# A change to a kernel

A Trainium2 kernel in Tile. Each change is traced through the code before it is run; then its result is given, and at the end why.

## The inputs

From the reference program:

~~~python
D_MODEL = 2048
BATCH = 1
SEQ = 256
DEPTH = 1
D_MIX = D_MODEL
GMLP_WIDTH = D_MIX // 2
GMLP_GROUP = 128
GMLP_HEADS = GMLP_WIDTH // GMLP_GROUP
CHUNK = 128
V_HEAD = 128
MLA_WIDTH = D_MIX - GMLP_WIDTH
MLA_HEADS = MLA_WIDTH // V_HEAD
QK_NOPE = 128
QK_ROPE = 64
Q_RANK = D_MODEL // 4
KV_RANK = D_MODEL // 8
IN_COLS = 2 * GMLP_WIDTH + Q_RANK + KV_RANK + QK_ROPE
D_FF = ((8 * D_MODEL // 3 + 255) // 256) * 256
Q_BLOCK = 128
ROPE_THETA = 10000.0
EPS = 1e-6
N_MOD = 9
kernel_name = "hybrid_gmlp_mla_macaron_adaln_encoder"
_first_inputs = setup_inputs
_narrow_inputs = setup_inputs
~~~

The reference program's inputs, by name, type and shape:

~~~text
x: float32 [1, 256, 2048]
c: float32 [1, 2048]
positions: int32 [1, 256]
w_ada: float32 [1, 2048, 18432]
b_ada: float32 [1, 18432]
ffn1_norm: float32 [1, 2048]
ffn1_w_gate: float32 [1, 2048, 5632]
ffn1_w_up: float32 [1, 2048, 5632]
ffn1_w_down: float32 [1, 5632, 2048]
mix_norm: float32 [1, 2048]
w_in: float32 [1, 2048, 2880]
gmlp_v_norm: float32 [1, 1024]
gmlp_w_s: float32 [1, 8, 128, 128]
gmlp_b_s: float32 [1, 8, 128]
q_lat_norm: float32 [1, 512]
w_uq: float32 [1, 512, 1536]
kv_lat_norm: float32 [1, 256]
w_ukv: float32 [1, 256, 2048]
q_nope_norm: float32 [1, 128]
q_rope_norm: float32 [1, 64]
k_nope_norm: float32 [1, 128]
k_rope_norm: float32 [1, 64]
out_norm_gmlp: float32 [1, 1024]
out_norm_mla: float32 [1, 1024]
w_out: float32 [1, 2048, 2048]
ffn2_norm: float32 [1, 2048]
ffn2_w_gate: float32 [1, 2048, 5632]
ffn2_w_up: float32 [1, 2048, 5632]
ffn2_w_down: float32 [1, 5632, 2048]
final_norm: float32 [1, 2048]
~~~

## The kernel

This version passes the check below.

~~~python
import math
from contextlib import ExitStack
import concourse.bass as bass
import concourse.tile as tile
from concourse import mybir
from concourse._compat import with_exitstack
F32 = mybir.dt.float32
F32R = mybir.dt.float32r
I32 = mybir.dt.int32
AF = mybir.ActivationFunctionType
ALU = mybir.AluOpType
AX = mybir.AxisListType
PSUM = bass.MemoryType.PSUM
P = 128
D = 2048
T = 256
KT = D // P
FF = 5632
NPG = 22
HALF_PG = 11
FK = 22
GROUPS = (3, 3, 3, 3, 4)
PASSES = ((0, 1), (2,), (3,))
EARLY = 4 * len(PASSES[0])
ADA_UP1 = (3,) * 11
ADA_DOWN1 = (1,) * 12 + (0,) * 4
ADA_MIX = {"ckv": (1, 1, 1, 1), "v0": (1, 1, 1, 0), "v1": (1, 1, 0, 1), "u0": (1, 1, 1, 0), "u1": (1, 1, 1, 0),
           "outA": (0, 0, 1, 1, 1, 0, 0, 0), "outM": (0,) * 8}
HEADS = 8
EPS = 1e-6
SCALE = (128 + 64) ** -0.5
SH1, SC1, G1, SH2, SC2, G2, SH3, SC3, G3 = range(9)
COLS = {}
_at = 0
for _name, _n in (
    ("b_ada", 144), ("ffn1_norm", 16), ("mix_norm", 16), ("ffn2_norm", 16), ("final_norm", 16),
    ("q_lat_norm", 4), ("kv_lat_norm", 2), ("q_nope_norm", 1), ("k_nope_norm", 1),
    ("out_norm_gmlp", 8), ("out_norm_mla", 8), ("b_s", 8), ("q_rope_norm", 64), ("k_rope_norm", 64),
    ("inv_freq", 64), ("ident", 128), ("c", 16),
):
    COLS[_name] = (_at, _n)
    _at += _n
NCST = _at
def _parts(value, bits, n):
    out = []
    for _ in range(n - 1):
        e = math.floor(math.log2(value))
        q = 2.0 ** (e - bits + 1)
        part = math.floor(value / q) * q
        out.append(part)
        value -= part
    out.append(value)
    return out
TWO_PI_PARTS = _parts(2.0 * math.pi, 11, 4)
@with_exitstack
def encoder_layer(ctx: ExitStack, tc: tile.TileContext, xT, pos, cst, vnorm, w_ada, gu1k, gu1, dn1,
                  win_a, win_b, wuq, wukv, w_sT, wout, gu2, dn2, outT, *gu1g):
    nc = tc.nc
    dve, act, pe, pool, sync = nc.vector, nc.scalar, nc.tensor, nc.gpsimd, nc.sync
    const = ctx.enter_context(tc.tile_pool(name="const", bufs=1))
    rawp = ctx.enter_context(tc.tile_pool(name="rawp", bufs=5))
    splitp = ctx.enter_context(tc.tile_pool(name="splitp", bufs=4))
    nslot = ctx.enter_context(tc.tile_pool(name="nslot", bufs=1))
    tmp = ctx.enter_context(tc.tile_pool(name="tmp", bufs=2))
    psum = ctx.enter_context(tc.tile_pool(name="psum", bufs=4, space=PSUM))
    h = const.tile([P, KT, T], F32, name="h")
    cs = const.tile([P, NCST], F32, name="cs")
    cb = const.tile([P, D], F32, name="cb")
    mods = const.tile([P, 9, KT], F32, name="mods")
    stats = const.tile([P, 192], F32, name="stats")
    ones_d = const.tile([P, 1], F32, name="ones_d")
    ones_w = const.tile([P, 1], F32, name="ones_w")
    half_m = const.tile([P, 16], F32, name="half_m")
    cosn = const.tile([P, 2, 32], F32, name="cosn")
    sinn = const.tile([P, 2, 32], F32, name="sinn")
    def col(name, a=0, b=None):
        s, n = COLS[name]
        return cs[:, s + a : s + (n if b is None else b)]
    ident = col("ident")
    b_ada = col("b_ada").rearrange("p (m d) -> p m d", m=9)
    sync.dma_start(cs, cst)
    for q in range(4):
        sync.dma_start(h[:, 4 * q : 4 * q + 4], xT[:, 4 * q : 4 * q + 4])
    pool.memset(ones_d, 1.0 / D)
    pool.memset(ones_w, 2.0 / D)
    pool.memset(half_m, -0.5)
    mark = {"stat": 0, "dve": None, "act": None}
    def stat(n):
        at = mark["stat"]
        mark["stat"] = at + n
        return stats[:, at : at + n]
    def bank(tag, name):
        return psum.tile([P, 512], F32, tag=tag, name=name)
    def mm(out, w, x, start, stop):
        return pe.matmul(out, w, x, start=start, stop=stop, skip_group_check=True)
    def mod_col(m, d, pieces=1, pinned=False):
        w = rawp.tile([P, D], F32, tag="raw", name=f"ada{m}_{d}")
        sync.dma_start(w, w_ada[m, d])
        def product():
            acc = mods[:, m, d : d + 1]
            for i in range(pieces):
                sl = slice(i * D // pieces, (i + 1) * D // pieces)
                dve.tensor_tensor_reduce(out=w[:, sl], in0=w[:, sl], in1=cb[:, sl], scale=0.5,
                                         scalar=acc if i else 0.0, op0=ALU.mult, op1=ALU.add, accum_out=acc)
        if pinned:
            with tc.issue_after(mark["dve"].ins):
                product()
        else:
            product()
    def mod_end(m, d0, d1, kind, gain=None):
        v = mods[:, m, d0:d1]
        dve.tensor_tensor(v, v, b_ada[:, m, d0:d1], op=ALU.add)
        if kind == "scale":
            dve.scalar_tensor_tensor(v, v, 1.0, col(gain, d0, d1), op0=ALU.add, op1=ALU.mult)
        elif kind == "gate":
            dve.tensor_scalar(v, v, 0.25, None, op0=ALU.mult)
    plan = []
    for m, kind, gain, d0, d1 in ((SC2, "scale", "mix_norm", 0, KT), (SH2, "shift", None, 0, KT),
                                  (G2, "plain", None, 0, KT), (SC3, "scale", "ffn2_norm", 0, EARLY),
                                  (SH3, "shift", None, 0, EARLY)):
        plan += [(m, d, (m, d0, d1, kind, gain) if d == d1 - 1 else None) for d in range(d0, d1)]
    def ada(n, pieces=1):
        for _ in range(min(n, len(plan))):
            m, d, end = plan.pop(0)
            mod_col(m, d, pieces, True)
            if end:
                mod_end(*end)
    def split(src, n=D, cut=D // 2):
        raw = rawp.tile([P, D], F32, tag="raw", name="raw")
        sync.dma_start(raw[:, :n], src)
        out = []
        for a, b in ((0, cut), (cut, n)):
            hi = splitp.tile([P, D // 2], F32R, tag="hi", name="whi")[:, : b - a]
            lo = splitp.tile([P, D // 2], F32R, tag="lo", name="wlo")[:, : b - a]
            mark["act"] = act.copy(hi, raw[:, a:b])
            mark["dve"] = dve.tensor_tensor(lo, raw[:, a:b], hi.bitcast(F32), op=ALU.subtract)
            out.append((hi, lo))
        return out
    def rstd(ss, n):
        r = stat(n)
        dve.tensor_scalar(ss, ss, EPS, None, op0=ALU.add)
        pool.tensor_tensor(r, ss, half_m[:, :n], op=ALU.pow)
        return r
    class RowNorm:
        def __init__(self, tiles):
            self.acc = tmp.tile([P, T], F32, tag="acc", name="acc")
            self.last = tiles - 1
        def add(self, d, src):
            if d == 0:
                act.activation(self.acc, src, AF.Square)
                return
            sq = tmp.tile([P, T], F32, tag="sq", name="sq")
            act.activation(sq, src, AF.Square)
            if d == self.last:
                self.sq = sq
            else:
                dve.tensor_tensor(self.acc, self.acc, sq, op=ALU.add)
        def done(self, weight):
            ps = bank("aux", "ps_ss")
            for src, first in ((self.acc, True), (self.sq, False)):
                for t in range(2):
                    mm(ps[:, t : t + 1], src[:, t * P : t * P + P], weight, first and t == 0, not first)
            return spread(ps)
    def spread(ps):
        ss = stat(2)
        dve.tensor_scalar(ss, ps[:, 0:2], EPS, None, op0=ALU.add)
        r = stat(2)
        pool.tensor_tensor(r, ss, half_m[:, :2], op=ALU.pow)
        rb = bank("aux", "ps_rb")
        for t in range(2):
            pe.transpose(rb[:, t * P : t * P + P], r[:, t : t + 1].to_broadcast([P, P]), ident)
        return rb[:, :T]
    def new_n():
        return (nslot.tile([P, KT, T], F32R, tag="nh", name="nh"), nslot.tile([P, KT, T], F32R, tag="nl", name="nl"))
    def make_n(n, rb, d, sh, gs):
        nr = tmp.tile([P, T], F32, tag="nr", name="nr")
        s = mods[:, sh, d : d + 1]
        hi, lo = n[0][:, d], n[1][:, d]
        dve.scalar_tensor_tensor(nr, h[:, d], mods[:, gs, d : d + 1], rb, op0=ALU.mult, op1=ALU.mult)
        act.activation(hi, nr, AF.Identity, bias=s)
        dve.scalar_tensor_tensor(lo, nr, s, hi.bitcast(F32), op0=ALU.add, op1=ALU.subtract)
    def acc_of(banks, f):
        return banks[f // 2][:, (f % 2) * T : (f % 2) * T + T]
    def gu_chunk(w, banks, n, kt0, nk, first, last):
        kts = [range(kt0, kt0 + (nk + 1) // 2), range(kt0 + (nk + 1) // 2, kt0 + nk)]
        for (whi, wlo), ks in zip(w, kts):
            hi, lo = (x.rearrange("p (k f c) -> p k f c", k=len(ks), f=4) for x in (whi, wlo))
            for k, kt in enumerate(ks):
                for f in range(4):
                    o = acc_of(banks, f)
                    mm(o, hi[:, k, f], n[0][:, kt], first and kt == kt0 and f % 2 == 0, False)
                    mm(o, hi[:, k, f], n[1][:, kt], False, False)
            for k, kt in enumerate(ks):
                for f in range(4):
                    mm(acc_of(banks, f), lo[:, k, f], n[0][:, kt], False, last and kt == kt0 + nk - 1)
    def swiglu(ftmp, src, slot):
        g, u = src[:, :T], src[:, T:]
        th = ftmp.tile([P, T], F32, tag="th", name="th")
        s = ftmp.tile([P, T], F32, tag="sg", name="sg")
        a = ftmp.tile([P, T], F32, tag="a", name="a")
        act.activation(th, g, AF.Tanh, scale=0.5)
        dve.scalar_tensor_tensor(s, th, 1.0, g, op0=ALU.add, op1=ALU.mult)
        dve.tensor_tensor(a, s, u, op=ALU.mult)
        act.copy(slot[:, 0], a)
        dve.tensor_tensor(slot[:, 1], a, slot[:, 0].bitcast(F32), op=ALU.subtract)
    def ffn(gu, dn, n, gate, ada_pg, ada_dn, lead, groups, prep, norm, before_down=None):
        with tc.tile_pool(name="actp", bufs=1) as actp, tc.tile_pool(name="ftmp", bufs=2) as ftmp:
            def tag(pg):
                return "acc" if pg % 2 == 0 else "aux"
            def finish(pg, banks, slots):
                for j in range(2):
                    f = pg * 2 + j
                    slot = actp.tile([P, 2, T], F32R, tag=f"a{f % FK}", name=f"s{f}")
                    swiglu(ftmp, banks[j], slot)
                    slots.append(slot)
            def keep_part(part, pg, banks):
                for j in range(2):
                    f = pg * 2 + j
                    part[f] = actp.tile([P, 512], F32, tag=f"a{f % FK}", name=f"p{f}")
                    act.copy(part[f], banks[j])
            def take_part(part, pg, banks):
                for j in range(2):
                    act.copy(banks[j], part[pg * 2 + j])
            def in_passes(slots):
                part = {}
                for kgs in PASSES:
                    for pg in range(HALF_PG):
                        banks = [bank(tag(pg), "gu") for _ in range(2)]
                        for kg in kgs:
                            prep(kg, pg)
                            w = split(gu[pg, kg])
                            if kg and kg == kgs[0]:
                                take_part(part, pg, banks)
                            gu_chunk(w, banks, n, kg * 4, 4, kg == 0, kg == 3)
                        if kgs[-1] == 3:
                            finish(pg, banks, slots)
                        else:
                            keep_part(part, pg, banks)
            def grouped(slots):
                part = {}
                banks = [bank(tag(pg), "gu") for pg in range(4) for _ in range(2)]
                for kt in range(GROUPS[0]):
                    scale_n = prep(0, kt)
                    w = split(lead[kt])
                    scale_n()
                    for half in range(2):
                        hi, lo = (x.rearrange("p (f c) -> p f c", f=8) for x in w[half])
                        for f in range(8):
                            o = acc_of(banks, half * 8 + f)
                            mm(o, hi[:, f], n[0][:, kt], kt == 0 and f % 2 == 0, False)
                            mm(o, hi[:, f], n[1][:, kt], False, False)
                        for f in range(8):
                            mm(acc_of(banks, half * 8 + f), lo[:, f], n[0][:, kt], False, kt == GROUPS[0] - 1)
                todo = []
                kt0 = 0
                for kg, nk in enumerate(GROUPS):
                    cuts = [0, nk] if nk <= 4 else [0, (nk + 1) // 2, nk]
                    for pg in range(0 if kg else 4, HALF_PG):
                        todo += [(kg, kt0, pg, a, b) for a, b in zip(cuts, cuts[1:])]
                    kt0 += nk
                def load(kg, kt0, pg, a, b):
                    if a == 0:
                        prep(kg, pg)
                    return split(groups[kg][pg][:, a * 512 : b * 512], (b - a) * 512, (b - a + 1) // 2 * 512)
                w = load(*todo[0])
                for pg in range(4):
                    keep_part(part, pg, banks[2 * pg : 2 * pg + 2])
                for i, (kg, kt0, pg, a, b) in enumerate(todo):
                    if a == 0:
                        banks = [bank(tag(pg), "gu") for _ in range(2)]
                        if kg:
                            take_part(part, pg, banks)
                    gu_chunk(w, banks, n, kt0 + a, b - a, kg == 0 and a == 0, b == GROUPS[kg])
                    if i + 1 < len(todo):
                        w = load(*todo[i + 1])
                    if b == GROUPS[kg]:
                        if kg < len(GROUPS) - 1:
                            keep_part(part, pg, banks)
                        else:
                            finish(pg, banks, slots)
            for half in range(2):
                pgs = range(half * HALF_PG, half * HALF_PG + HALF_PG)
                slots = []
                if half == 0:
                    (grouped if lead is not None else in_passes)(slots)
                else:
                    for i, pg in enumerate(pgs):
                        banks = [bank(tag(pg), "gu") for _ in range(2)]
                        for kg in range(4):
                            w = split(gu[pg - (HALF_PG if lead is not None else 0), kg])
                            if kg < ada_pg[half][i]:
                                ada(1)
                            gu_chunk(w, banks, n, kg * 4, 4, kg == 0, kg == 3)
                        finish(pg, banks, slots)
                for d in range(KT):
                    if half == 0 and before_down:
                        before_down(d)
                    o = bank("acc" if d % 2 else "aux", "dn")[:, :T]
                    for c2 in range(2):
                        w = split(dn[half, d, c2], 11 * P, 6 * P)
                        if c2 < ada_dn[half][d]:
                            ada(1)
                        for part_, k0 in ((0, 0), (1, 6)):
                            hi, lo = (x.rearrange("p (k c) -> p k c", c=P) for x in w[part_])
                            ks = range(6 if part_ == 0 else 5)
                            for k in ks:
                                a = slots[c2 * 11 + k0 + k]
                                mm(o, hi[:, k], a[:, 0], c2 == 0 and part_ == 0 and k == 0, False)
                                mm(o, hi[:, k], a[:, 1], False, False)
                            for k in ks:
                                mm(o, lo[:, k], slots[c2 * 11 + k0 + k][:, 0], False, c2 == 1 and k0 + k == 10)
                    dve.scalar_tensor_tensor(h[:, d], o, mods[:, gate, d : d + 1], h[:, d], op0=ALU.mult, op1=ALU.add)
                    if half == 1:
                        norm.add(d, h[:, d])
    with tc.tile_pool(name="ctmp", bufs=2) as ctmp:
        c = col("c")
        th = ctmp.tile([P, KT], F32, bufs=1, name="thc")
        act.activation(th, c, AF.Tanh, scale=0.5)
        dve.scalar_tensor_tensor(th, th, 1.0, c, op0=ALU.add, op1=ALU.mult)
        for q in range(4):
            ps = bank("acc", "ps_c")
            for k in range(4):
                kt = 4 * q + k
                mm(ps[:, k * P : k * P + P], th[:, kt : kt + 1].to_broadcast([P, P]), ident, True, True)
            act.copy(cb[:, 512 * q : 512 * q + 512], ps)
        acc = ctmp.tile([P, 4, T], F32, bufs=1, name="accx")
        for q in range(4):
            sq = acc if q == 0 else ctmp.tile([P, 4, T], F32, tag="sqx", name="sqx")
            act.activation(sq.rearrange("p a b -> p (a b)"), h[:, 4 * q : 4 * q + 4].rearrange("p a b -> p (a b)"),
                           AF.Square)
            if q:
                dve.tensor_tensor(acc, acc, sq, op=ALU.add)
        dve.tensor_tensor(acc[:, 0:2], acc[:, 0:2], acc[:, 2:4], op=ALU.add)
        ps = bank("aux", "ps_x")
        for t in range(2):
            for k in range(2):
                mm(ps[:, t : t + 1], acc[:, k, t * P : t * P + P], ones_d, k == 0, k == 1)
        rb = spread(ps)
    def rotary_tables(tmp):
        pi = const.tile([P, 2], I32, name="pi")
        pf = stat(2)
        sync.dma_start(pi, pos)
        dve.tensor_copy(pf, pi)
        ang, kk, kh, rc = (tmp[:, 0, 64 * i : 64 * i + 64].rearrange("p (t f) -> p t f", t=2) for i in range(4))
        invf = col("inv_freq").rearrange("p (t f) -> p t f", t=2)
        for t in range(2):
            dve.tensor_scalar(ang[:, t], invf[:, t], pf[:, t : t + 1], None, op0=ALU.mult)
        magic = 1.5 * 2.0 ** 23
        big = magic * 2.0 ** 11
        dve.tensor_scalar(kk, ang, 1.0 / (2.0 * math.pi), magic, op0=ALU.mult, op1=ALU.add)
        dve.tensor_scalar(kk, kk, magic, None, op0=ALU.subtract)
        dve.tensor_scalar(kh, kk, big, None, op0=ALU.add)
        dve.tensor_scalar(kh, kh, big, None, op0=ALU.subtract)
        dve.tensor_tensor(kk, kk, kh, op=ALU.subtract)
        for p in TWO_PI_PARTS:
            dve.scalar_tensor_tensor(ang, kh, -p, ang, op0=ALU.mult, op1=ALU.add)
            dve.scalar_tensor_tensor(ang, kk, -p, ang, op0=ALU.mult, op1=ALU.add)
        lim = 3.1415925
        dve.tensor_scalar(rc, ang, math.pi / 2, None, op0=ALU.add)
        dve.tensor_scalar(kk, rc, math.pi, -2.0 * math.pi, op0=ALU.is_gt, op1=ALU.mult)
        dve.tensor_tensor(rc, rc, kk, op=ALU.add)
        dve.tensor_scalar(ang, ang, lim, -lim, op0=ALU.min, op1=ALU.max)
        dve.tensor_scalar(rc, rc, lim, -lim, op0=ALU.min, op1=ALU.max)
        with tc.issue_after(mark["act"].ins):
            act.activation(sinn, ang, AF.Sin)
            act.activation(cosn, rc, AF.Sin)
    n1 = new_n()
    rb1 = tmp.tile([P, T], F32, tag="sq", name="rb1")
    act.copy(rb1, rb)
    def scale_shift(d):
        mod_end(SC1, d, d + 1, "scale", "ffn1_norm")
        mod_end(SH1, d, d + 1, "shift")
        make_n(n1, rb1, d, SH1, SC1)
    ahead = {}
    at = 0
    for kg, nk in enumerate(GROUPS[:-1]):
        at += nk
        pgs = range(4 if kg == 0 else 0, HALF_PG)
        jobs = [(m, d) for d in range(at, at + GROUPS[kg + 1]) for m in (SC1, SH1)]
        for i, pg in enumerate(pgs):
            ahead[kg, pg] = jobs[i * len(jobs) // len(pgs) : (i + 1) * len(jobs) // len(pgs)]
    lead_in = [True]
    def prep1(kg, pg):
        if lead_in[0]:
            mod_col(SC1, pg)
            mod_col(SH1, pg)
            lead_in[0] = pg < GROUPS[0] - 1
            return lambda: scale_shift(pg)
        for m, d in ahead.get((kg, pg), ()):
            mod_col(m, d)
            if m == SH1:
                scale_shift(d)
    def gate_col(m):
        def load(d):
            mod_col(m, d, 1, True)
            mod_end(m, d, d + 1, "gate")
        return load
    none = [0] * KT
    norm = RowNorm(KT)
    ffn(gu1, dn1, n1, G1, (none, ADA_UP1), (none, ADA_DOWN1), gu1k, gu1g, prep1, norm, gate_col(G1))
    rb2 = norm.done(ones_d)
    n2 = new_n()
    with tc.tile_pool(name="mix", bufs=1) as mix, tc.tile_pool(name="mtmp", bufs=1) as mtmp:
        u = mix.tile([P, 2, 1024], F32, name="u")
        vg = mix.tile([P, 2, 1024], F32, name="vg")
        cqT = mix.tile([P, 2, 4, T], F32R, tag="cm", name="cqT")
        ckvT = mix.tile([P, 2, 2, T], F32R, name="ckvT")
        kpeT = mix.tile([P, T], F32, name="kpeT")
        kT = mix.tile([P, 8, T], F32, name="kT")
        vat = mix.tile([P, 2, 1024], F32, name="vat")
        def pair(tag, name, n=512):
            return [bank(tag, name)[:, :n] for _ in range(2)]
        def a_form(w, banks, lhs, kts, first, last):
            per = len(kts) // 2
            for half in range(2):
                hi, lo = (x.rearrange("p (k c) -> p k c", k=per) for x in w[half])
                ks = kts[half * per : half * per + per]
                for i, kt in enumerate(ks):
                    for t in range(2):
                        tok = slice(t * P, t * P + P)
                        mm(banks[t], lhs[0][:, kt, tok], hi[:, i], first and half == 0 and i == 0, False)
                        mm(banks[t], lhs[1][:, kt, tok], hi[:, i], False, False)
                for i, kt in enumerate(ks):
                    for t in range(2):
                        mark["pe"] = mm(banks[t], lhs[0][:, kt, t * P : t * P + P], lo[:, i], False,
                                        last and half == 1 and i == per - 1)
        def proj(i, kg, banks, n_ada, prep=False):
            if prep:
                for d in range(kg * 4, kg * 4 + 4):
                    make_n(n2, rb2, d, SH2, SC2)
            w = split(win_a[i, kg])
            ada(n_ada)
            a_form(w, banks, n2, list(range(kg * 4, kg * 4 + 4)), kg == 0, kg == 3)
        def sumsq(src, acc, n, scratch):
            act.activation(scratch, src, AF.Square, scale=1.0 / math.sqrt(n), accum_out=acc)
        def transpose_split(src, kts, dst, gain):
            for k0 in range(0, kts, 2):
                ps = bank("aux", "tp")
                for k in range(k0, k0 + 2):
                    for t in range(2):
                        o = (k - k0) * T + t * P
                        pe.transpose(ps[:, o : o + P], src[:, t, k * P : k * P + P], ident)
                for k in range(k0, k0 + 2):
                    s = ps[:, (k - k0) * T : (k - k0) * T + T]
                    g = col(gain, k, k + 1)
                    act.activation(dst[0][:, k], s, AF.Identity, scale=g)
                    dve.scalar_tensor_tensor(dst[1][:, k], s, g, dst[0][:, k].bitcast(F32), op0=ALU.mult,
                                             op1=ALU.subtract)
        def rotate(dst, x, heads):
            shp = [P, 2, heads, 32]
            ca, sa = cosn.unsqueeze(2).to_broadcast(shp), sinn.unsqueeze(2).to_broadcast(shp)
            x1, x2 = x[:, :, :, :32], x[:, :, :, 32:]
            p1, p2, p3, p4 = (mtmp.tile(shp, F32, tag=f"p{i}", name=f"p{i}") for i in range(4))
            dve.tensor_tensor(p1, x1, ca, op=ALU.mult)
            dve.tensor_tensor(p2, x2, sa, op=ALU.mult)
            dve.tensor_tensor(p3, x1, sa, op=ALU.mult)
            dve.tensor_tensor(p4, x2, ca, op=ALU.mult)
            dve.tensor_tensor(dst[:, :, :, :32], p1, p2, op=ALU.subtract)
            dve.tensor_tensor(dst[:, :, :, 32:], p3, p4, op=ALU.add)
        banks = pair("acc", "cq")
        for kg in range(4):
            proj(0, kg, banks, 0, True)
        rotary_tables(mix.tile([P, 2, 512], F32, tag="g", bufs=2, name="angles"))
        cq = mix.tile([P, 2, 512], F32, tag="g", bufs=2, name="cq")
        ss = stat(2)
        for t in range(2):
            sumsq(banks[t], ss[:, t : t + 1], 512, cq[:, t])
        r = rstd(ss, 2)
        for t in range(2):
            act.activation(cq[:, t], banks[t], AF.Identity, scale=r[:, t : t + 1])
        banks = pair("acc", "ckv", 320)
        for kg in range(4):
            w = split(win_b[kg], 1280, 640)
            ada(ADA_MIX["ckv"][kg])
            a_form(w, banks, n2, list(range(kg * 4, kg * 4 + 4)), kg == 0, kg == 3)
        transpose_split(cq, 4, (cqT[:, 0], cqT[:, 1]), "q_lat_norm")
        ckv = mix.tile([P, 2, 512], F32, tag="g", bufs=2, name="ckv")
        kpd = ckv[:, :, 384:512].rearrange("p t (a b) -> p t a b", a=2)
        ss = stat(4)
        for t in range(2):
            sumsq(banks[t][:, :256], ss[:, t : t + 1], 256, ckv[:, t, :256])
            sumsq(banks[t][:, 256:], ss[:, 2 + t : 3 + t], 64, ckv[:, t, 256:320])
        r = rstd(ss, 4)
        for t in range(2):
            act.activation(ckv[:, t, :256], banks[t][:, :256], AF.Identity, scale=r[:, t : t + 1])
            dve.scalar_tensor_tensor(ckv[:, t, 256:320], banks[t][:, 256:], r[:, 2 + t : 3 + t], col("k_rope_norm"),
                                     op0=ALU.mult, op1=ALU.mult)
        rotate(kpd[:, :, 0:1], ckv[:, :, 256:320].unsqueeze(2), 1)
        dve.tensor_copy(kpd[:, :, 1], kpd[:, :, 0])
        vn = mix.tile([P, 1024], F32, tag="pp", bufs=2, name="vn")
        wsT = mix.tile([P, 8, P], F32, tag="pp", bufs=2, name="wsT")
        ssv = stat(4)
        def gelu_v(i, banks):
            for t in range(2):
                v = vg[:, t, i * 512 : i * 512 + 512]
                act.activation(v, banks[t], AF.Gelu_apprx_tanh)
                sumsq(v, ssv[:, 2 * i + t : 2 * i + t + 1], 1024, u[:, t, i * 512 : i * 512 + 512])
        def gelu_u(i, banks):
            for t in range(2):
                act.activation(u[:, t, i * 512 : i * 512 + 512], banks[t], AF.Gelu_apprx_tanh)
        banks = pair("acc", "v0")
        for kg in range(4):
            proj(1, kg, banks, ADA_MIX["v0"][kg])
            if kg == 1:
                ps = bank("aux", "tpk")
                for t in range(2):
                    pe.transpose(ps[:, t * P : t * P + P], kpd[:, t].rearrange("p a b -> p (a b)"), ident)
                act.copy(kpeT, ps[:, :T])
                transpose_split(ckv, 2, (ckvT[:, 0], ckvT[:, 1]), "kv_lat_norm")
        gelu_v(0, banks)
        sync.dma_start(vn, vnorm)
        sync.dma_start(wsT, w_sT)
        def kv_proj(w, g, name):
            banks = pair("aux", name)
            cols = slice(g * 512, g * 512 + 512)
            for i in range(2):
                for t in range(2):
                    tok = slice(t * P, t * P + P)
                    mm(banks[t], ckvT[:, 0, i, tok], w[i][0][:, cols], i == 0, False)
                    mm(banks[t], ckvT[:, 1, i, tok], w[i][0][:, cols], False, False)
            for i in range(2):
                for t in range(2):
                    mm(banks[t], ckvT[:, 0, i, t * P : t * P + P], w[i][1][:, cols], False, i == 1)
            return banks
        def k_group(w, g):
            banks = kv_proj(w, g, "kproj")
            kn = mix.tile([P, 2, 512], F32, tag="g", bufs=2, name="kn")
            ss = stat(8)
            for t in range(2):
                for hd in range(4):
                    sl = slice(hd * P, hd * P + P)
                    sumsq(banks[t][:, sl], ss[:, t * 4 + hd : t * 4 + hd + 1], 128, kn[:, t, sl])
            r = rstd(ss, 8)
            for t in range(2):
                dve.tensor_tensor(kn[:, t].rearrange("p (a b) -> p a b", a=4),
                                  banks[t].rearrange("p (a b) -> p a b", a=4),
                                  r[:, t * 4 : t * 4 + 4].unsqueeze(2).to_broadcast([P, 4, P]), op=ALU.mult)
            return kn
        def k_flip(kn, g):
            for h0 in range(0, 4, 2):
                ps = bank("aux", "tpkn")
                for hd in range(2):
                    for t in range(2):
                        o = hd * T + t * P
                        pe.transpose(ps[:, o : o + P], kn[:, t, (h0 + hd) * P : (h0 + hd) * P + P], ident)
                act.activation(kT[:, g * 4 + h0 : g * 4 + h0 + 2].rearrange("p a b -> p (a b)"), ps, AF.Identity,
                               scale=col("k_nope_norm"))
        def v_group(w, g):
            banks = kv_proj(w, g, "vproj")
            for t in range(2):
                act.copy(vat[:, t, g * 512 : g * 512 + 512], banks[t])
        def q_group(g, tag="aux"):
            banks = pair(tag, "qproj", 384)
            w = split(wuq[g], 1536, 768)
            a_form(w, banks, (cqT[:, 0], cqT[:, 1]), [0, 1, 2, 3], True, True)
            qn = mix.tile([P, 2, 512], F32, tag="g", bufs=2, name="qn")
            ss = stat(8)
            for t in range(2):
                for j in range(2):
                    for sl, n, i in ((slice(j * P, j * P + P), 128, j), (slice(256 + j * 64, 320 + j * 64), 64, 2 + j)):
                        sumsq(banks[t][:, sl], ss[:, t * 4 + i : t * 4 + i + 1], n, qn[:, t, sl])
            r = rstd(ss, 8)
            for t in range(2):
                for j in range(2):
                    act.activation(qn[:, t, j * P : j * P + P], banks[t][:, j * P : j * P + P], AF.Identity,
                                   scale=r[:, t * 4 + j : t * 4 + j + 1])
                    dve.scalar_tensor_tensor(qn[:, t, 256 + j * 64 : 320 + j * 64],
                                             banks[t][:, 256 + j * 64 : 320 + j * 64],
                                             r[:, t * 4 + 2 + j : t * 4 + 3 + j], col("q_rope_norm"),
                                             op0=ALU.mult, op1=ALU.mult)
            rotate(qn[:, :, 384:512].rearrange("p t (a b) -> p t a b", a=2),
                   qn[:, :, 256:384].rearrange("p t (a b) -> p t a b", a=2), 2)
            return qn
        def q_flip(qn):
            ps = bank("aux", "tpq")
            for j in range(2):
                for t in range(2):
                    o = j * T + t * P
                    pe.transpose(ps[:, o : o + P], qn[:, t, j * P : j * P + P], ident)
            qT = mix.tile([P, 2, T], F32, tag="qT", bufs=2, name="qT")
            act.activation(qT.rearrange("p a b -> p (a b)"), ps, AF.Identity, scale=col("q_nope_norm"))
            ps = bank("aux", "tpr")
            for t in range(2):
                pe.transpose(ps[:, t * P : t * P + P], qn[:, t, 384:512], ident)
            qrT = mix.tile([P, T], F32, tag="qrT", bufs=2, name="qrT")
            act.copy(qrT, ps[:, :T])
            return qT, qrT
        banks = pair("acc", "v1")
        proj(2, 0, banks, ADA_MIX["v1"][0])
        proj(2, 1, banks, ADA_MIX["v1"][1])
        w = split(wukv[0])
        kn0 = k_group(w, 0)
        proj(2, 2, banks, ADA_MIX["v1"][2])
        k_flip(kn0, 0)
        kn1 = k_group(w, 1)
        proj(2, 3, banks, ADA_MIX["v1"][3])
        gelu_v(1, banks)
        k_flip(kn1, 1)
        w = split(wukv[1])
        v_group(w, 0)
        dve.tensor_tensor(ssv[:, 0:2], ssv[:, 0:2], ssv[:, 2:4], op=ALU.add)
        r = rstd(ssv[:, 0:2], 2)
        for t in range(2):
            dve.scalar_tensor_tensor(vg[:, t], vg[:, t], r[:, t : t + 1], vn, op0=ALU.mult, op1=ALU.mult)
        v_group(w, 1)
        banks = pair("acc", "u0")
        for kg in range(4):
            proj(3, kg, banks, ADA_MIX["u0"][kg])
            if kg == 0:
                qs = [q_group(0)]
        gelu_u(0, banks)
        ssA = stat(4)
        def gate(i):
            for t in range(2):
                sl = slice(i * 512, i * 512 + 512)
                dve.tensor_tensor(u[:, t, sl], u[:, t, sl], vg[:, t, sl], op=ALU.mult)
                sumsq(u[:, t, sl], ssA[:, 2 * i + t : 2 * i + t + 1], 1024, vg[:, t, sl])
        def rstd2(ss):
            dve.tensor_tensor(ss[:, 0:2], ss[:, 0:2], ss[:, 2:4], op=ALU.add)
            return rstd(ss[:, 0:2], 2)
        for hg in range(2):
            for t in range(2):
                ps = bank("aux", "spat")
                for j in range(4):
                    hd = hg * 4 + j
                    mm(ps[:, j * P : j * P + P], wsT[:, hd], vg[:, t, hd * P : hd * P + P], True, True)
                for j in range(4):
                    hd = hg * 4 + j
                    act.activation(vg[:, t, hd * P : hd * P + P], ps[:, j * P : j * P + P], AF.Identity,
                                   bias=col("b_s", hd, hd + 1))
        gate(0)
        banks = pair("acc", "u1")
        qT = []
        for kg in range(4):
            proj(4, kg, banks, ADA_MIX["u1"][kg])
            if kg == 0:
                qT.append(q_flip(qs[0]))
                qs.append(q_group(1))
            if kg == 2:
                qT.append(q_flip(qs[1]))
        gelu_u(1, banks)
        mA = None
        def a_rows():
            rA = rstd2(ssA)
            for i in range(2):
                for t in range(2):
                    sl = slice(i * 512, i * 512 + 512)
                    dve.tensor_scalar(u[:, t, sl], u[:, t, sl], rA[:, t : t + 1], None, op0=ALU.mult)
        def a_flip():
            mA = nslot.tile([P, KT, T], F32R, tag="nl", name="mA")
            transpose_split(u, 8, (mA[:, :8], mA[:, 8:]), "out_norm_gmlp")
            return mA
        mT = mix.tile([P, 8, T], F32, tag="cm", name="mT")
        norm_m = RowNorm(8)
        def scores(g, j):
            rows = slice(64 * j, 64 * j + 64)
            qt, qrt = qT[g]
            sc = bank("aux", "sc")
            for t in range(2):
                o = sc[:, t * T : t * T + T]
                mm(o, qt[:, j, t * P : t * P + P], kT[:, g * 2 + j], True, False)
                mm(o, qrt[rows, t * P : t * P + P], kpeT[rows], False, True)
            mx, sm, rs = stat(2), stat(2), stat(2)
            dve.tensor_reduce(mx, sc.rearrange("p (a b) -> p a b", a=2), axis=AX.X, op=ALU.max)
            dve.tensor_scalar(mx, mx, -SCALE, None, op0=ALU.mult)
            pp = mix.tile([P, 2, 2, T], F32, tag="pp", bufs=2, name="pp")
            for t in range(2):
                act.activation(pp[:, 0, t], sc[:, t * T : t * T + T], AF.Exp, bias=mx[:, t : t + 1], scale=SCALE,
                               accum_out=sm[:, t : t + 1])
            dve.reciprocal(rs, sm)
            for t in range(2):
                dve.tensor_scalar(pp[:, 0, t], pp[:, 0, t], rs[:, t : t + 1], None, op0=ALU.mult)
            return pp
        def values(hd, pp, after):
            ps = bank("aux", "tpp")
            with tc.issue_after(after.ins):
                for kh in range(2):
                    for t in range(2):
                        o = kh * T + t * P
                        pe.transpose(ps[:, o : o + P], pp[:, 0, t, kh * P : kh * P + P], ident)
            act.copy(pp[:, 1].rearrange("p a b -> p (a b)"), ps)
            av = bank("aux", "av")[:, :T]
            for kh in range(2):
                mm(av, vat[:, kh, hd * P : hd * P + P], pp[:, 1, kh], kh == 0, kh == 1)
            act.copy(mT[:, hd], av)
            norm_m.add(hd, mT[:, hd])
        def out_pair(part, dp, m, after=None):
            w = split(wout[part, dp])
            ada(ADA_MIX["outM" if part else "outA"][dp], 2)
            for e in range(2):
                d = dp * 2 + e
                hi, lo = (x.rearrange("p (k c) -> p k c", k=8) for x in w[e])
                o = bank("acc", "wo")[:, :T]
                for k in range(8):
                    mm(o, hi[:, k], m[:, k], k == 0, False)
                    mm(o, hi[:, k], m[:, 8 + k], False, False)
                for k in range(8):
                    mark["pe"] = mm(o, lo[:, k], m[:, k], False, k == 7)
                dve.scalar_tensor_tensor(h[:, d], o, mods[:, G2, d : d + 1], h[:, d], op0=ALU.mult, op1=ALU.add)
                if after:
                    after(d, h[:, d])
        gate(1)
        a_rows()
        pps = {}
        pps[0] = scores(0, 0)
        qs.append(q_group(2, "acc"))
        mA = a_flip()
        pps[1] = scores(0, 1)
        values(0, pps[0], mark["pe"])
        qs.append(q_group(3, "acc"))
        qT.append(q_flip(qs[2]))
        pps[2] = scores(1, 0)
        values(1, pps[1], mark["pe"])
        qT.append(q_flip(qs[3]))
        out_pair(0, 0, mA)
        pps[3] = scores(1, 1)
        values(2, pps[2], mark["pe"])
        out_pair(0, 1, mA)
        pps[4] = scores(2, 0)
        values(3, pps[3], mark["pe"])
        out_pair(0, 2, mA)
        pps[5] = scores(2, 1)
        values(4, pps[4], mark["pe"])
        out_pair(0, 3, mA)
        pps[6] = scores(3, 0)
        values(5, pps[5], mark["pe"])
        out_pair(0, 4, mA)
        pps[7] = scores(3, 1)
        values(6, pps[6], mark["pe"])
        out_pair(0, 5, mA)
        values(7, pps[7], mark["pe"])
        rbm = norm_m.done(ones_w)
        mM = nslot.tile([P, KT, T], F32R, tag="nh", name="mM")
        for k in range(8):
            hr = tmp.tile([P, T], F32, tag="nr", name="hr")
            g = col("out_norm_mla", k, k + 1)
            dve.tensor_tensor(hr, rbm, mT[:, k], op=ALU.mult)
            act.activation(mM[:, k], hr, AF.Identity, scale=g)
            dve.scalar_tensor_tensor(mM[:, 8 + k], hr, g, mM[:, k].bitcast(F32), op0=ALU.mult, op1=ALU.subtract)
        out_pair(0, 6, mA)
        out_pair(0, 7, mA)
        norm = RowNorm(KT)
        for dp in range(8):
            out_pair(1, dp, mM, norm.add)
        ada(len(plan))
    rb3 = norm.done(ones_d)
    n3 = new_n()
    rb3s = tmp.tile([P, T], F32, tag="acc", name="rb3s")
    ahead3 = {}
    cut = EARLY // 4
    chunks = [(kg, pg) for kgs in PASSES[:-1] for pg in range(HALF_PG) for kg in kgs][cut:]
    jobs = [(m, d) for d in range(EARLY, KT) for m in (SC3, SH3)]
    for i, at in enumerate(chunks):
        ahead3[at] = jobs[i * len(jobs) // len(chunks) : (i + 1) * len(jobs) // len(chunks)]
    def prep3(kg, pg):
        if pg == 0 and kg < cut:
            for d in range(kg * 4, kg * 4 + 4):
                make_n(n3, rb3, d, SH3, SC3)
            if kg == 0:
                act.copy(rb3s, rb3)
        for m, d in ahead3.get((kg, pg), ()):
            mod_col(m, d, 1, True)
            if m == SH3:
                mod_end(SC3, d, d + 1, "scale", "ffn2_norm")
                mod_end(SH3, d, d + 1, "shift")
                make_n(n3, rb3s, d, SH3, SC3)
    norm = RowNorm(KT)
    ffn(gu2, dn2, n3, G3, (none, none), (none, none), None, None, prep3, norm, gate_col(G3))
    rb = norm.done(ones_d)
    with tc.tile_pool(name="fin", bufs=1) as fin:
        o = fin.tile([P, KT, T], F32, name="o")
        rbs = fin.tile([P, T], F32, name="rbs")
        for d in range(KT):
            act.activation(h[:, d], h[:, d], AF.Identity, scale=col("final_norm", d, d + 1))
        for eng, a, b in ((dve, 0, 2), (pool, 12, 13), (dve, 2, 4), (pool, 13, 14), (dve, 4, 7), (pool, 14, 15), (dve, 7, 10), (pool, 15, 16), (dve, 10, 12)):
            if a == 12:
                act.copy(rbs, rb)
            r = rb if eng is dve else rbs
            eng.tensor_tensor(o[:, a:b], h[:, a:b], r.unsqueeze(1).to_broadcast([P, b - a, T]), op=ALU.mult)
            sync.dma_start(outT[:, a:b], o[:, a:b])
def _layout(inputs):
    import numpy as np
    a = {k: np.asarray(v) for k, v in inputs.items()}
    keep = np.ascontiguousarray
    def columns(v, n):
        return v.reshape(n, P).T
    def rows(v):
        return np.broadcast_to(v.reshape(1, -1), (P, v.size))
    def gate_up(g, u):
        w = np.stack([g.reshape(4, 4, P, NPG, 2, P), u.reshape(4, 4, P, NPG, 2, P)], axis=5)
        return keep(w.transpose(3, 0, 2, 1, 4, 5, 6).reshape(NPG, 4, P, D))
    def down(w):
        return keep(w.reshape(2, 2, 11, P, KT, P).transpose(0, 4, 1, 3, 2, 5).reshape(2, KT, 2, P, 11 * P))
    inv_freq = (10000.0 ** (-np.arange(0, 64, 2, dtype=np.float32) / np.float32(64))).astype(np.float32)
    cst = np.concatenate([
        columns(a["b_ada"], 144), columns(a["ffn1_norm"], 16), columns(a["mix_norm"], 16), columns(a["ffn2_norm"], 16),
        columns(a["final_norm"], 16), columns(a["q_lat_norm"], 4), columns(a["kv_lat_norm"], 2),
        columns(a["q_nope_norm"], 1), columns(a["k_nope_norm"], 1), columns(a["out_norm_gmlp"], 8),
        columns(a["out_norm_mla"], 8), a["gmlp_b_s"][0].T, rows(a["q_rope_norm"]), rows(a["k_rope_norm"]),
        rows(np.concatenate([inv_freq, inv_freq])), np.eye(P, dtype=np.float32),
        columns(a["c"], 16),
    ], axis=1)
    w_in = a["w_in"][0]
    parts = [w_in[:, 2048:2560], w_in[:, 1024:1536], w_in[:, 1536:2048], w_in[:, 0:512], w_in[:, 512:1024]]
    win_a = np.stack([p.reshape(4, 4, P, 512).transpose(0, 2, 1, 3).reshape(4, P, D) for p in parts])
    win_b = w_in[:, 2560:].reshape(4, 4, P, 320).transpose(0, 2, 1, 3).reshape(4, P, 1280)
    uq = a["w_uq"][0].reshape(4, P, 4, 2, 192)
    uq = np.concatenate([uq[..., :128].reshape(4, P, 4, 256), uq[..., 128:].reshape(4, P, 4, 128)], axis=-1)
    uq = uq.transpose(2, 1, 0, 3).reshape(4, P, 1536)
    ukv = a["w_ukv"][0].reshape(2, P, 8, 2, P).transpose(3, 1, 0, 2, 4).reshape(2, P, D)
    wout = a["w_out"][0].reshape(2, 8, P, 8, 2, P).transpose(0, 3, 2, 4, 1, 5).reshape(2, 8, P, D)
    gu1 = gate_up(a["ffn1_w_gate"][0], a["ffn1_w_up"][0])
    k_major = gu1[:HALF_PG].reshape(HALF_PG, 4, P, 4, 512).transpose(1, 3, 0, 2, 4).reshape(KT, HALF_PG, P, 512)
    gu1k = keep(k_major[: GROUPS[0], :4].transpose(0, 2, 1, 3).reshape(GROUPS[0], P, D))
    starts = np.cumsum((0,) + GROUPS)
    gu1g = {
        f"gu1_{g}": keep(k_major[starts[g] : starts[g + 1]].transpose(1, 2, 0, 3).reshape(HALF_PG, P, GROUPS[g] * 512))
        for g in range(len(GROUPS))
    }
    return {
        "xT": keep(a["x"][0].T.reshape(KT, P, T).transpose(1, 0, 2)),
        "pos": keep(a["positions"].reshape(2, P).T),
        "cst": keep(cst),
        "vnorm": keep(rows(a["gmlp_v_norm"])),
        "w_ada": keep(a["w_ada"][0].reshape(D, 9, KT, P).transpose(1, 2, 3, 0)),
        "gu1k": gu1k,
        "gu1": keep(gu1[HALF_PG:]),
        "dn1": down(a["ffn1_w_down"][0]),
        "win_a": keep(win_a),
        "win_b": keep(win_b),
        "wuq": keep(uq),
        "wukv": keep(ukv),
        "w_sT": keep(a["gmlp_w_s"][0].transpose(2, 0, 1)),
        "wout": keep(wout),
        "gu2": gate_up(a["ffn2_w_gate"][0], a["ffn2_w_up"][0]),
        "dn2": down(a["ffn2_w_down"][0]),
        **gu1g,
    }
def kernel(**inputs):
    import numpy as _np
    import concourse.bacc as _bacc
    import concourse.tile as _tile
    from concourse import mybir as _mybir
    from concourse.bass_utils import run_bass_kernel_spmd as _run
    nc = _bacc.Bacc("TRN2", target_bir_lowering=False, num_devices=1)
    arrays, args = {}, []
    for name, a in _layout(inputs).items():
        arrays[f"in_{name}_dram"] = a
        args.append(nc.dram_tensor(f"in_{name}_dram", a.shape, _mybir.dt.from_np(a.dtype), kind="ExternalInput").ap())
    out = nc.dram_tensor("out_0_dram", (P, KT, T), F32, kind="ExternalOutput").ap()
    with _tile.TileContext(nc) as tc:
        encoder_layer(tc, *args[:16], out, *args[16:])
    r = _run(nc, [arrays], core_ids=[0])
    got = r.results[0]["out_0_dram"]
    return _np.ascontiguousarray(got.transpose(1, 0, 2).reshape(D, T).T.reshape(1, T, D))
~~~

## The check

Each version is built for the chip and then run in the instruction-level simulator with its race detector on. The run must end, and the outputs must be finite and agree with the reference within bounds. A version can fail by a data race, a semaphore race, a deadlock, NaN or inf, wrong values, a read of memory that it has not written, or a refusal by the build. The simulator fills memory that was never written with NaN and refuses most reads of bytes that still belong to an earlier tile. Tile gives a tile its slot at its first write; tiles of one tag take their slots in the order in which the code first writes them, while other ready work may be reordered; a deadlock over slots is found when the kernel is built. The race detector takes semaphore waits and drains, with what follows from them, as order. Queue order serves between TensorE's matmuls and transposes, except in the row-tile case below; on another engine it does not order a compute instruction's write after an earlier compute instruction's read, whatever the distance. It also counts as data races, when nothing orders them, two engines on one PSUM bank and 32-partition quadrant, reads included; two matmuls from different row tiles of one tiling mode into one bank and quadrant; and two Pool instructions in which different Q7 cores both read or both write the same 16 partitions, the cores being counted from each operand's start partition. A wait on an engine's compute instruction covers its earlier compute instructions. Most reads of SBUF or PSUM bytes last written under another tensor's name are refused, padding included.

## Change 1, to the kernel above

~~~diff
--- before.py
+++ after.py
@@ -33,14 +33,16 @@
 COLS = {}
 _at = 0
 for _name, _n in (
-    ("b_ada", 144), ("ffn1_norm", 16), ("mix_norm", 16), ("ffn2_norm", 16), ("final_norm", 16),
+    ("ident", 128), ("c", 16), ("b_ada", 144), ("ffn1_norm", 16),
+    ("mix_norm", 16), ("ffn2_norm", 16), ("final_norm", 16),
     ("q_lat_norm", 4), ("kv_lat_norm", 2), ("q_nope_norm", 1), ("k_nope_norm", 1),
     ("out_norm_gmlp", 8), ("out_norm_mla", 8), ("b_s", 8), ("q_rope_norm", 64), ("k_rope_norm", 64),
-    ("inv_freq", 64), ("ident", 128), ("c", 16),
+    ("inv_freq", 64),
 ):
     COLS[_name] = (_at, _n)
     _at += _n
 NCST = _at
+NCST1 = COLS["mix_norm"][0]
 def _parts(value, bits, n):
     out = []
     for _ in range(n - 1):
@@ -64,7 +66,8 @@
     tmp = ctx.enter_context(tc.tile_pool(name="tmp", bufs=2))
     psum = ctx.enter_context(tc.tile_pool(name="psum", bufs=4, space=PSUM))
     h = const.tile([P, KT, T], F32, name="h")
-    cs = const.tile([P, NCST], F32, name="cs")
+    cs1 = const.tile([P, NCST1], F32, name="cs1")
+    cs2 = const.tile([P, NCST - NCST1], F32, name="cs2")
     cb = const.tile([P, D], F32, name="cb")
     mods = const.tile([P, 9, KT], F32, name="mods")
     stats = const.tile([P, 192], F32, name="stats")
@@ -75,10 +78,11 @@
     sinn = const.tile([P, 2, 32], F32, name="sinn")
     def col(name, a=0, b=None):
         s, n = COLS[name]
+        cs, s = (cs1, s) if s < NCST1 else (cs2, s - NCST1)
         return cs[:, s + a : s + (n if b is None else b)]
     ident = col("ident")
     b_ada = col("b_ada").rearrange("p (m d) -> p m d", m=9)
-    sync.dma_start(cs, cst)
+    sync.dma_start(cs1, cst[:, :NCST1])
     for q in range(4):
         sync.dma_start(h[:, 4 * q : 4 * q + 4], xT[:, 4 * q : 4 * q + 4])
     pool.memset(ones_d, 1.0 / D)
@@ -125,7 +129,7 @@
             mod_col(m, d, pieces, True)
             if end:
                 mod_end(*end)
-    def split(src, n=D, cut=D // 2):
+    def split(src, n=D, cut=D // 2, second=None):
         raw = rawp.tile([P, D], F32, tag="raw", name="raw")
         sync.dma_start(raw[:, :n], src)
         out = []
@@ -133,7 +137,10 @@
             hi = splitp.tile([P, D // 2], F32R, tag="hi", name="whi")[:, : b - a]
             lo = splitp.tile([P, D // 2], F32R, tag="lo", name="wlo")[:, : b - a]
             mark["act"] = act.copy(hi, raw[:, a:b])
-            mark["dve"] = dve.tensor_tensor(lo, raw[:, a:b], hi.bitcast(F32), op=ALU.subtract)
+            if a and second is not None:
+                second.tensor_tensor(lo, raw[:, a:b], hi.bitcast(F32), op=ALU.subtract)
+            else:
+                mark["dve"] = dve.tensor_tensor(lo, raw[:, a:b], hi.bitcast(F32), op=ALU.subtract)
             out.append((hi, lo))
         return out
     def rstd(ss, n):
@@ -155,20 +162,31 @@
                 self.sq = sq
             else:
                 dve.tensor_tensor(self.acc, self.acc, sq, op=ALU.add)
-        def done(self, weight):
+        def done(self, weight, warm=False):
             ps = bank("aux", "ps_ss")
             for src, first in ((self.acc, True), (self.sq, False)):
                 for t in range(2):
-                    mm(ps[:, t : t + 1], src[:, t * P : t * P + P], weight, first and t == 0, not first)
-            return spread(ps)
-    def spread(ps):
+                    last = mm(ps[:, t : t + 1], src[:, t * P : t * P + P], weight, first and t == 0, not first)
+                if warm and first:
+                    keep_warm(last, 3)
+            return spread(ps, last if warm else None)
+    def keep_warm(after, n):
+        idle = bank("aux", "idle")
+        with tc.issue_after(after.ins):
+            for _ in range(n):
+                mm(idle[:, :P], ident, cb[:, :P], True, True)
+    def spread(ps, warm=None):
+        if warm is not None:
+            keep_warm(warm, 3)
         ss = stat(2)
         dve.tensor_scalar(ss, ps[:, 0:2], EPS, None, op0=ALU.add)
         r = stat(2)
         pool.tensor_tensor(r, ss, half_m[:, :2], op=ALU.pow)
         rb = bank("aux", "ps_rb")
         for t in range(2):
-            pe.transpose(rb[:, t * P : t * P + P], r[:, t : t + 1].to_broadcast([P, P]), ident)
+            last = pe.transpose(rb[:, t * P : t * P + P], r[:, t : t + 1].to_broadcast([P, P]), ident)
+        if warm is not None:
+            keep_warm(last, 4)
         return rb[:, :T]
     def new_n():
         return (nslot.tile([P, KT, T], F32R, tag="nh", name="nh"), nslot.tile([P, KT, T], F32R, tag="nl", name="nl"))
@@ -241,7 +259,7 @@
                 banks = [bank(tag(pg), "gu") for pg in range(4) for _ in range(2)]
                 for kt in range(GROUPS[0]):
                     scale_n = prep(0, kt)
-                    w = split(lead[kt])
+                    w = split(lead[kt], second=pool)
                     scale_n()
                     for half in range(2):
                         hi, lo = (x.rearrange("p (f c) -> p f c", f=8) for x in w[half])
@@ -398,7 +416,8 @@
     none = [0] * KT
     norm = RowNorm(KT)
     ffn(gu1, dn1, n1, G1, (none, ADA_UP1), (none, ADA_DOWN1), gu1k, gu1g, prep1, norm, gate_col(G1))
-    rb2 = norm.done(ones_d)
+    sync.dma_start(cs2, cst[:, NCST1:])
+    rb2 = norm.done(ones_d, True)
     n2 = new_n()
     with tc.tile_pool(name="mix", bufs=1) as mix, tc.tile_pool(name="mtmp", bufs=1) as mtmp:
         u = mix.tile([P, 2, 1024], F32, name="u")
@@ -743,7 +762,7 @@
         for dp in range(8):
             out_pair(1, dp, mM, norm.add)
         ada(len(plan))
-    rb3 = norm.done(ones_d)
+    rb3 = norm.done(ones_d, True)
     n3 = new_n()
     rb3s = tmp.tile([P, T], F32, tag="acc", name="rb3s")
     ahead3 = {}
@@ -793,12 +812,12 @@
         return keep(w.reshape(2, 2, 11, P, KT, P).transpose(0, 4, 1, 3, 2, 5).reshape(2, KT, 2, P, 11 * P))
     inv_freq = (10000.0 ** (-np.arange(0, 64, 2, dtype=np.float32) / np.float32(64))).astype(np.float32)
     cst = np.concatenate([
-        columns(a["b_ada"], 144), columns(a["ffn1_norm"], 16), columns(a["mix_norm"], 16), columns(a["ffn2_norm"], 16),
-        columns(a["final_norm"], 16), columns(a["q_lat_norm"], 4), columns(a["kv_lat_norm"], 2),
+        np.eye(P, dtype=np.float32), columns(a["c"], 16), columns(a["b_ada"], 144), columns(a["ffn1_norm"], 16),
+        columns(a["mix_norm"], 16), columns(a["ffn2_norm"], 16), columns(a["final_norm"], 16),
+        columns(a["q_lat_norm"], 4), columns(a["kv_lat_norm"], 2),
         columns(a["q_nope_norm"], 1), columns(a["k_nope_norm"], 1), columns(a["out_norm_gmlp"], 8),
         columns(a["out_norm_mla"], 8), a["gmlp_b_s"][0].T, rows(a["q_rope_norm"]), rows(a["k_rope_norm"]),
-        rows(np.concatenate([inv_freq, inv_freq])), np.eye(P, dtype=np.float32),
-        columns(a["c"], 16),
+        rows(np.concatenate([inv_freq, inv_freq])),
     ], axis=1)
     w_in = a["w_in"][0]
     parts = [w_in[:, 2048:2560], w_in[:, 1024:1536], w_in[:, 1536:2048], w_in[:, 0:512], w_in[:, 512:1024]]
~~~

### Trace

1. The hunks in order.
- COLS is reordered to ident 128, c 16, b_ada 144, ffn1_norm 16, then mix_norm and the rest. NCST1 becomes the start of mix_norm.
- The tile `cs` is replaced by `cs1` [P, NCST1] and `cs2` [P, NCST - NCST1], both in pool const.
- `col` picks one of the two tiles. The first DMA now loads only `cs1`.
- `split` gains `second`; with it, the second half's lo subtraction goes to that engine.
- `RowNorm.done` and `spread` gain `warm`; `keep_warm` adds idle matmuls into fresh aux banks.
- The lead loop in `grouped` uses `split(lead[kt], second=pool)`.
- `sync.dma_start(cs2, cst[:, NCST1:])` is written after the first `ffn(...)` call, and two `done` calls pass True.
- The host's `cst` concatenation is reordered.

2. Offsets. ident is at 0, c at 128, b_ada at 144, ffn1_norm at 288 and mix_norm at 304, so NCST1 = 304. The remaining widths are 16+16+16+4+2+1+1+8+8+8+64+64+64 = 272, so NCST = 576. The old sum was also 576: 144+64+4+2+1+1+8+8+8+64+64+64+128+16. The host lists eye, c, b_ada, ffn1_norm, mix_norm, ffn2_norm, final_norm, the latent norms, the nope norms, the out norms, b_s, the rope norms, then inv_freq. Host and device columns match one for one, and the two slices cover 304 and 272 columns.

3. Tile choice in `col`. The test is `s < NCST1`: ident, c, b_ada and ffn1_norm (start 288, end 304) go to `cs1`. mix_norm has s = 304, and 304 < 304 is false, so it goes to `cs2` at offset 0. The rebinding of `cs` inside `col` is local to the function, so Python accepts it. No column set straddles the cut.

4. Who writes `cs2`, and when is it first read? Its only writer is `sync.dma_start(cs2, cst[:, NCST1:])`, placed after `ffn(gu1, dn1, n1, G1, ...)` has been traced in full. Do any calls inside that ffn use a `cs2` name? The early ones do not: the prologue uses `c` and `ident`, and `scale_shift` uses `mod_end(SC1, d, d + 1, "scale", "ffn1_norm")`, with b_ada and ffn1_norm in `cs1`. `gate_col(G1)` calls `mod_end(..., "gate")`, which reads only b_ada. All of these close on `cs1`.

5. The remaining readers inside ffn1 are the `ada` calls. The arguments are `(none, ADA_UP1), (none, ADA_DOWN1)`, so half 0 makes none, and half 1 uses ADA_UP1 = (3,)*11. In half 1, `if kg < ada_pg[half][i]: ada(1)` runs for kg = 0, 1, 2 of each page.
- First trip, i = 0: plan entries 0, 1, 2, which are (SC2, 0), (SC2, 1), (SC2, 2), with end None.
- After i = 4, 15 entries are gone.
- Trip i = 5, kg = 0: entry 15, (SC2, 15), whose end is (SC2, 0, 16, "scale", "mix_norm").
- Last trip, i = 10: entry 32, the first of G2.
ADA_DOWN1 adds 12 more, to 45 entries, all still G2.

6. The entry at i = 5 runs `mod_end(*end)`, and with kind "scale" that is `dve.scalar_tensor_tensor(v, v, 1.0, col(gain, d0, d1), op0=ALU.add, op1=ALU.mult)`. `col("mix_norm", 0, 16)` is `cs2[:, 0:16]`. In code order this DVE read comes before the single DMA that writes `cs2`. Could the scheduler still put the DMA first? Dependencies are tracked from the order of accesses: a read followed by a write is write-after-read, so the DMA is held behind the read and not the reverse. At the read, `cs2` has had no write under its name and, since a tile gets its slot at first write, no slot either. In the old code `sync.dma_start(cs, cst)` at the top supplied these bytes. The question is answered against the change: a read of never-written memory, met on every schedule.

7. Other `cs2` readers: ffn2_norm is met at the 60th plan entry, in the mix part and after the DMA; the latent norms, rope norms, b_s and inv_freq are also later. So mix_norm is the only early one, and one is enough.

8. The Pool subtraction. `second.tensor_tensor(lo, raw[:, a:b], hi.bitcast(F32), op=ALU.subtract)` has only SBUF operands; the Trainium skill bars GpSimd from PSUM and lists `tensor_tensor` as an ordinary op there. Each core works on its own 16 partitions and all operands start at partition 0, so no two cores share partitions. `hi` is written by ACT and read by Pool, which Tile orders by its semaphore. `mark["dve"]` is still set by the first half (`a` = 0 takes the else branch), so later pinned columns have an anchor.

9. `keep_warm`. Operands `ident` (cs1) and `cb[:, :P]` are fp32 SBUF, both written in the prologue; the output is [P, 128] fp32, 512 bytes in its own 2 KiB bank. For `done(…, True)` the aux order is ps_ss, idle, idle, ps_rb, idle: five tiles over four slots. The fifth needs one of the four slots back; the last reader of ps_ss is the `dve.tensor_scalar` in `spread`. That reader needs only the finished statistics matmuls, so no cycle forms. A `start=True` in the idle bank clears bits only there, so the open ps_ss group keeps its sums. `last` is bound in both loops before use.

10. Space: `cs1` plus `cs2` hold 304+272 = 576 columns, the same as before, so growth is at most padding.

11. Weighing: the `split` change, the warm matmuls and the host reorder close. The `cs2` load sits after ffn1 while the SC2 scale inside ffn1's second half reads mix_norm from it. This fault is certain. It may surface as a stopped build on a tile without a slot or as NaN, but its nature is a read of bytes never written; the forecast is that failure.

Verdict before the run: it reads memory that it has not written, or goes out of bounds (chance of passing: 3 in 100).

### Result

The version read memory that it had not written, or went out of bounds.

~~~text
RuntimeError: Attempt to read data for sbuf tensor cs2_75 (id: 8) accessed memory that's uninitialized
~~~

## Trying a fix

Step 6 found this: `cs2_75 (id: 8)` is `cs2`, and its uninitialized bytes are the `mix_norm` columns at 304 of `cst`, read ahead of the load. Cutting at `ffn2_norm` puts them in `cs1` and keeps the late load of the rest.

~~~diff
--- before.py
+++ after.py
@@ -43,5 +43,5 @@
     _at += _n
 NCST = _at
-NCST1 = COLS["mix_norm"][0]
+NCST1 = COLS["ffn2_norm"][0]
 def _parts(value, bits, n):
     out = []
~~~

The cut becomes 320, so `cs1` and `cs2` hold 320 and 256 columns, still 576. In ffn1 `ada` takes 33 + 12 = 45 entries; `ffn2_norm` is first used by the 56th, in the mix part, after the load. The other `cs2` names are read there or later. What remains is a fault hidden behind the first one, in the warm matmuls: their five aux tiles over four slots form no cycle, and nothing reads `idle`. Chance of passing: 88 in 100.

The patched version passed the check.

The pass confirms that every column read through `cs2` is now loaded first: only `mix_norm` moved, to `cs1`. The patch cures the fault and leaves the late load in place. It gives up little: the first load grows by 16 columns, to 320. The Pool subtraction and `keep_warm` passed in the same run, so the check met no fault hidden behind the first one, but neither was tested alone. The patched version was not run on a chip.

## Why change 1 failed

The rule is the check's: a program may not read memory that it has not written. Tile orders accesses as the code writes them, so a write placed after a read is made to wait for that read and cannot supply it. Before the change `sync.dma_start(cs, cst)` at the top covered every column.

The fault would matter on hardware too: the code would scale SC2 with whatever bytes SBUF held (inferred, not run).

The trace in hindsight. Step 6 decided it, on the count of step 5, which recounts correctly: 15 entries after i = 4, entry 15 ending SC2, 33 + 12 = 45 in all.
Step 7 is false in "met at the 60th plan entry": SC3 has EARLY = 8 entries after 48, so its end is the 56th, still in the mix part and after the DMA.
Step 11's open alternatives, "a stopped build on a tile without a slot or as NaN", are settled: the simulator refused the read itself. The patched version keeps the Pool subtraction and the `keep_warm` matmuls, which supports steps 8 and 9.

To carry over. When one constant tile is split and part of its load is moved later, run every read of its columns, gain arguments included, through the column table, also in work interleaved into earlier phases (here the pinned `ada` calls in half 1), and compare the first read of the moved part with the new DMA in code order.
